# Reordering of the layer-0 gate evacuation, the second-norm squares and sums, the first-group low-part order, and the prompt transposes

A Trainium2 kernel in raw Bass, reviewed for correctness before it was run.

## The reference

~~~python
import jax, jax.numpy as jnp
from jax import lax
import numpy as np
D_MODEL = 1024
BATCH = 1
SEQ = 512
DEPTH = 2
DEC_BATCH = 1
DEC_SEQ = 64
PAST_LEN = 1024
CHUNK = 64
MIX = D_MODEL
A_HEADS = 8
A_KV_HEADS = 2
A_HEAD_DIM = (MIX // 2) // A_HEADS
WINDOW = 128
WINDOW_CHUNKS = WINDOW // CHUNK
ROPE_THETA = 500000.0
ROPE_DIM = A_HEAD_DIM // 4
M_HEADS = 4
M_HEAD_DIM = (MIX // 2) // M_HEADS
D_FF = 4 * D_MODEL
NORM_EPS = 1e-6
NEG = -1e30
A_Q = A_HEADS * A_HEAD_DIM
A_KV = A_KV_HEADS * A_HEAD_DIM
M_W = M_HEADS * M_HEAD_DIM
IN_COLS = A_Q + 2 * A_KV + 4 * M_W + 2 * M_HEADS
kernel_name = 'hymba_mlstm_swa_sink_streaming_step'
def rmsnorm(x, g):
    xf = x.astype(jnp.float32)
    r = lax.rsqrt(jnp.mean(xf * xf, axis=-1, keepdims=True) + NORM_EPS)
    return (xf * r * g.astype(jnp.float32)).astype(x.dtype)
def partial_rotary(x, pos):
    half = ROPE_DIM // 2
    inv = ROPE_THETA ** (-(jnp.arange(half, dtype=jnp.float32) * 2.0 / ROPE_DIM))
    ang = pos[:, None] * inv[None, :]
    cos = jnp.cos(ang)[None, :, None, :]
    sin = jnp.sin(ang)[None, :, None, :]
    xf = x.astype(jnp.float32)
    x1 = xf[..., :half]
    x2 = xf[..., half:ROPE_DIM]
    out = jnp.concatenate([x1 * cos - x2 * sin, x2 * cos + x1 * sin, xf[..., ROPE_DIM:]], axis=-1)
    return out.astype(x.dtype)
def sink_attention(q, k, v, valid, sink):
    B, N, Lq, H, d = q.shape
    G = k.shape[3]
    R = H // G
    qf = q.astype(jnp.float32).reshape(B, N, Lq, G, R, d)
    s = jnp.einsum('bnqgrd,bnkgd->bngrqk', qf, k.astype(jnp.float32)) * (d ** -0.5)
    s = jnp.where(valid[None, :, None, None, None, :], s, NEG)
    sk = sink.astype(jnp.float32).reshape(1, 1, G, R, 1, 1)
    mx = jnp.maximum(jnp.max(s, axis=-1, keepdims=True), sk)
    p = jnp.exp(s - mx)
    p = p / (jnp.sum(p, axis=-1, keepdims=True) + jnp.exp(sk - mx))
    o = jnp.einsum('bngrqk,bnkgd->bnqgrd', p, v.astype(jnp.float32))
    return o.reshape(B, N, Lq, H * d)
def banded_prompt_attention(q, k, v, sink):
    B, T, H, d = q.shape
    NC = T // CHUNK
    P = WINDOW_CHUNKS * CHUNK
    pad = ((0, 0), (P, 0), (0, 0), (0, 0))
    kc = jnp.pad(k, pad).reshape(B, NC + WINDOW_CHUNKS, CHUNK, A_KV_HEADS, d)
    vc = jnp.pad(v, pad).reshape(B, NC + WINDOW_CHUNKS, CHUNK, A_KV_HEADS, d)
    kb = jnp.concatenate([kc[:, j:j + NC] for j in range(WINDOW_CHUNKS + 1)], axis=2)
    vb = jnp.concatenate([vc[:, j:j + NC] for j in range(WINDOW_CHUNKS + 1)], axis=2)
    key_pos = (jnp.arange(NC)[:, None] - WINDOW_CHUNKS) * CHUNK + jnp.arange((WINDOW_CHUNKS + 1) * CHUNK)[None, :]
    valid = key_pos >= 0
    o = sink_attention(q.reshape(B, NC, CHUNK, H, d), kb, vb, valid, sink)
    return o.reshape(B, T, H * d)
def sample_attention(q, k_new, v_new, k_cache, v_cache, sink):
    B, S, H, d = q.shape
    kk = jnp.concatenate([k_cache.astype(k_new.dtype), k_new], axis=1)[:, None]
    vv = jnp.concatenate([v_cache.astype(v_new.dtype), v_new], axis=1)[:, None]
    valid = jnp.ones((1, kk.shape[2]), dtype=bool)
    o = sink_attention(q[:, None], kk, vv, valid, sink)
    return o.reshape(B, S, H * d)
def mlstm_chunkwise(q, k, v, ig, lf, C0, n0, m0, L):
    B, T, H, d = q.shape
    NC = T // L
    def blk(a):
        return a.astype(jnp.float32).reshape(B, NC, L, H, d).transpose(1, 0, 3, 2, 4)
    def gblk(a):
        return a.astype(jnp.float32).reshape(B, NC, L, H).transpose(1, 0, 3, 2)
    causal = jnp.tril(jnp.ones((L, L), dtype=bool))
    def step(carry, xs):
        C, n, m = carry
        qc, kc, vc, ic, fc = xs
        b = jnp.cumsum(fc, axis=-1)
        D = b[..., :, None] - b[..., None, :] + ic[..., None, :]
        D = jnp.where(causal, D, NEG)
        inter = b + m[..., None]
        mt = jnp.maximum(inter, jnp.max(D, axis=-1))
        S = jnp.einsum('bhtd,bhsd->bhts', qc, kc) * jnp.exp(D - mt[..., None])
        w_inter = jnp.exp(inter - mt)
        num = jnp.einsum('bhts,bhsd->bhtd', S, vc) + w_inter[..., None] * jnp.einsum('bhvk,bhtk->bhtv', C, qc)
        den = jnp.sum(S, axis=-1) + w_inter * jnp.einsum('bhk,bhtk->bht', n, qc)
        h = num / jnp.maximum(jnp.abs(den), jnp.exp(-mt))[..., None]
        mL = mt[..., -1]
        ws = jnp.exp(b[..., -1:] - b + ic - mL[..., None])
        decay = jnp.exp(b[..., -1] + m - mL)
        C_new = decay[..., None, None] * C + jnp.einsum('bhs,bhsv,bhsk->bhvk', ws, vc, kc)
        n_new = decay[..., None] * n + jnp.einsum('bhs,bhsk->bhk', ws, kc)
        return (C_new, n_new, mL), h
    carry0 = (C0.astype(jnp.float32), n0.astype(jnp.float32), m0.astype(jnp.float32))
    (C, n, m), hs = lax.scan(step, carry0, (blk(q), blk(k), blk(v), gblk(ig), gblk(lf)))
    h = hs.transpose(1, 0, 3, 2, 4).reshape(B, T, H, d)
    return h, C, n, m
def layer(x, pos, C0, n0, m0, k_cache, v_cache, chunk_len,
          g1, w_in, gate_b, sink, mnorm_g, w_out, g2, w_up, w_down):
    B, T, _ = x.shape
    h = rmsnorm(x, g1)
    z = h @ w_in
    sizes = [A_Q, A_KV, A_KV, M_W, M_W, M_W, M_W, M_HEADS]
    idx = [int(s) for s in np.cumsum(sizes)]
    aq, ak, av, mq, mk, mv, mo, mi, mf = jnp.split(z, idx, axis=-1)
    aq = partial_rotary(aq.reshape(B, T, A_HEADS, A_HEAD_DIM), pos)
    ak = partial_rotary(ak.reshape(B, T, A_KV_HEADS, A_HEAD_DIM), pos)
    av = av.reshape(B, T, A_KV_HEADS, A_HEAD_DIM)
    if k_cache is None:
        attn = banded_prompt_attention(aq, ak, av, sink)
        k_rows = ak[:, -WINDOW:]
        v_rows = av[:, -WINDOW:]
    else:
        attn = sample_attention(aq, ak, av, k_cache, v_cache, sink)
        k_rows = ak
        v_rows = av
    gb = gate_b.astype(jnp.float32)
    ig = mi.astype(jnp.float32) + gb[:M_HEADS]
    lf = jax.nn.log_sigmoid(mf.astype(jnp.float32) + gb[M_HEADS:])
    hm, C, n, m = mlstm_chunkwise(
        mq.reshape(B, T, M_HEADS, M_HEAD_DIM),
        mk.reshape(B, T, M_HEADS, M_HEAD_DIM) * (M_HEAD_DIM ** -0.5),
        mv.reshape(B, T, M_HEADS, M_HEAD_DIM),
        ig, lf, C0, n0, m0, chunk_len)
    hm = rmsnorm(hm, mnorm_g.reshape(M_HEADS, M_HEAD_DIM)).reshape(B, T, M_W)
    hm = hm * jax.nn.sigmoid(mo.astype(jnp.float32))
    mix = jnp.concatenate([attn.astype(x.dtype), hm.astype(x.dtype)], axis=-1)
    x = x + mix @ w_out
    u = rmsnorm(x, g2) @ w_up
    x = x + jnp.square(jax.nn.relu(u)) @ w_down
    return x, k_rows, v_rows, C, n, m
def setup_inputs(seed: int = 0) -> dict:
    key = jax.random.key(seed)
    ks = jax.random.split(key, 20)
    f32 = jnp.float32
    nrm = lambda k, s: jax.random.normal(k, s, dtype=f32)
    gate_b = jnp.concatenate([
        0.1 * nrm(ks[9], (DEPTH, M_HEADS)),
        jnp.linspace(3.0, 6.0, M_HEADS, dtype=f32)[None, :] + 0.1 * nrm(ks[10], (DEPTH, M_HEADS))], axis=-1)
    return {
        'x_prompt': nrm(ks[0], (BATCH, SEQ, D_MODEL)),
        'x_sample': nrm(ks[1], (DEC_BATCH, DEC_SEQ, D_MODEL)),
        'cache_k': nrm(ks[2], (DEPTH, DEC_BATCH, WINDOW, A_KV_HEADS, A_HEAD_DIM)),
        'cache_v': nrm(ks[3], (DEPTH, DEC_BATCH, WINDOW, A_KV_HEADS, A_HEAD_DIM)),
        'state_C': 0.1 * nrm(ks[4], (DEPTH, DEC_BATCH, M_HEADS, M_HEAD_DIM, M_HEAD_DIM)),
        'state_n': 0.1 * nrm(ks[5], (DEPTH, DEC_BATCH, M_HEADS, M_HEAD_DIM)),
        'state_m': 0.5 * nrm(ks[6], (DEPTH, DEC_BATCH, M_HEADS)),
        'norm1_g': 1.0 + 0.02 * nrm(ks[7], (DEPTH, D_MODEL)),
        'w_in': nrm(ks[8], (DEPTH, D_MODEL, IN_COLS)) * D_MODEL ** -0.5,
        'gate_b': gate_b,
        'attn_sink': 0.5 * nrm(ks[11], (DEPTH, A_HEADS)),
        'mnorm_g': 1.0 + 0.02 * nrm(ks[12], (DEPTH, M_W)),
        'w_out': nrm(ks[13], (DEPTH, MIX, D_MODEL)) * MIX ** -0.5,
        'norm2_g': 1.0 + 0.02 * nrm(ks[14], (DEPTH, D_MODEL)),
        'w_up': nrm(ks[15], (DEPTH, D_MODEL, D_FF)) * D_MODEL ** -0.5,
        'w_down': nrm(ks[16], (DEPTH, D_FF, D_MODEL)) * D_FF ** -0.5,
        'final_g': 1.0 + 0.02 * nrm(ks[17], (D_MODEL,)),
    }
def reference(x_prompt, x_sample, cache_k, cache_v, state_C, state_n, state_m,
              norm1_g, w_in, gate_b, attn_sink, mnorm_g, w_out, norm2_g, w_up, w_down, final_g):
    Bp, T, _ = x_prompt.shape
    Bs, S, _ = x_sample.shape
    pos_p = jnp.arange(T, dtype=jnp.float32)
    pos_s = jnp.arange(S, dtype=jnp.float32) + float(PAST_LEN)
    zC = jnp.zeros((Bp, M_HEADS, M_HEAD_DIM, M_HEAD_DIM), jnp.float32)
    zn = jnp.zeros((Bp, M_HEADS, M_HEAD_DIM), jnp.float32)
    zm = jnp.zeros((Bp, M_HEADS), jnp.float32)
    yp, ys = x_prompt, x_sample
    pk, pv, pC, pn, pm = [], [], [], [], []
    sk, sv, sC, sn, sm = [], [], [], [], []
    for l in range(DEPTH):
        w = (norm1_g[l], w_in[l], gate_b[l], attn_sink[l], mnorm_g[l], w_out[l], norm2_g[l], w_up[l], w_down[l])
        yp, k_r, v_r, C, n, m = layer(yp, pos_p, zC, zn, zm, None, None, CHUNK, *w)
        pk.append(k_r); pv.append(v_r); pC.append(C); pn.append(n); pm.append(m)
        ys, k_r, v_r, C, n, m = layer(ys, pos_s, state_C[l], state_n[l], state_m[l], cache_k[l], cache_v[l], S, *w)
        sk.append(k_r); sv.append(v_r); sC.append(C); sn.append(n); sm.append(m)
    y_prompt = rmsnorm(yp, final_g)
    y_sample = rmsnorm(ys, final_g)
    return (y_prompt, y_sample,
            jnp.stack(pk), jnp.stack(pv), jnp.stack(pC), jnp.stack(pn), jnp.stack(pm),
            jnp.stack(sk), jnp.stack(sv), jnp.stack(sC), jnp.stack(sn), jnp.stack(sm))
_drawn_inputs = setup_inputs
def setup_inputs(seed=0):
    import zlib
    import numpy as np
    out = dict(_drawn_inputs(seed))
    spreads = {}
    factors = {'attn_sink': 8.0, 'mnorm_g': 5.29, 'final_g': 8.245, 'norm2_g': 2.972}
    for name, (base, spread) in spreads.items():
        noise = np.random.default_rng([zlib.crc32(name.encode()), seed]).standard_normal(out[name].shape)
        drawn = base * np.exp(spread * noise) if base else spread * noise
        out[name] = __import__('jax').numpy.asarray(drawn.astype(out[name].dtype))
    for name, factor in factors.items():
        out[name] = (out[name] * factor).astype(out[name].dtype)
    return out
~~~

## The kernel before

This version passed the check below.

Parts that the change does not touch are left out, as marked.

~~~python
from contextlib import ExitStack
import concourse.bass as bass
from concourse import mybir
F32 = mybir.dt.float32
F32R = mybir.dt.float32r
ALU = mybir.AluOpType
ACT = mybir.ActivationFunctionType
AX = mybir.AxisListType
P = 128
DM = 1024
KT = DM // P
SEQ, DEC = 512, 64
T = SEQ + DEC
HALF = T // 2
DEPTH = 2
L = 64
NC = T // L
SAMPLE = NC - 1
NP = (NC + 1) // 2
WIN = 128
AH, AG, AD = 8, 2, 64
AJ = AH // AG
MH, MD = 4, 128
AQ, AKV, MW = AH * AD, AG * AD, MH * MD
COL_K, COL_V = AQ, AQ + AKV
COL_MQ = AQ + 2 * AKV
COL_MK, COL_MV, COL_MO = COL_MQ + MW, COL_MQ + 2 * MW, COL_MQ + 3 * MW
COL_GATE = COL_MQ + 4 * MW
GATE_AT = P - 2 * MH
FF = 4 * DM
GROUPS = FF // DM
EPS = 1e-6
A_SCALE = float(AD) ** -0.5
K_SCALE = float(MD) ** -0.5
ROPE_DIM = AD // 4
E_TOP, E_LOW = 1e30, 1e-36
PAST = 1024
S_GATE = 0
S_AK, S_AV = 1, 2
S_AQ = 3
S_MK, S_MQ, S_MO, S_MV = 7, 11, 15, 19
S_WOA, S_WOM = 23, 27
S_MLP = 31
SLOTS = S_MLP + GROUPS * KT
TILES = SLOTS + 8
PAIRS = (S_MLP + 1) // 2 + GROUPS * KT
UP = GROUPS * KT // 2
C_ID, C_ONE, C_COS, C_SIN = 0, 128, 256, 832
C_R = 1408
R_SEL, R_ROW, R_NEG, R_ID = 0, 1024, 1536, 2048
R_COLS = 2176
# ... lines 52 to 77 left out
S_FILL = 6
A_FILL = (9, 3, 1)
P_FILL = (2, 2)
M_FILL = (2, 2, 2)
M_LAST = (2, 1, 0)
def hymba_step(nc, inputs, outs):
# ... lines 84 to 86 left out
    with ExitStack() as ctx:
        def sem(name):
            return ctx.enter_context(nc.semaphore(name))
# ... lines 90 to 182 left out
        psum = ctx.enter_context(nc.psum_tensor("psum", [P, 8, 512], F32))
# ... lines 184 to 301 left out
        def _(sp):
# ... lines 303 to 306 left out
            def load_x(q):
                rows2, cols = slice(q % 2 * 2, q % 2 * 2 + 2), slice(q // 2 * 512, (q // 2 + 1) * 512)
                sp.dma_start(xp[:, rows2, cols], x_prompt[0, q % 2 * 2 * P:(q % 2 + 1) * 2 * P, cols].rearrange(
                    "(t p) c -> p t c", p=P)).then_inc(s_xin[q], 16)
            load_x(0)
            load_x(1)
# ... lines 313 to 371 left out
        def _(pool):
            chain = [0]
            def link(ins):
                chain[0] += 1
                ins.then_inc(s_pool, 1)
                pool.wait_ge(s_pool, chain[0])
            def squares(n):
                if n:
                    pool.wait_ge(s_ss, n)
# ... lines 381 to 405 left out
        def _(act):
# ... lines 407 to 411 left out
            A = nc.scalar.activation
            zf = z[:, :, :].rearrange("p a t -> p (a t)")
            def split(g):
                if g >= SLOTS * DEPTH:
                    return
# ... lines 417 to 419 left out
                if g >= 2:
                    act.wait_ge(s_tile, end_tile(g - 2))
                if s == 0:
                    act.wait_ge(s_gz, 2)
# ... lines 424 to 441 left out
            def rms_of(n):
# ... lines 443 to 445 left out
                A(tmp[1][:], rms[:], ACT.Square, scale=0.5 ** 0.5)
                A(two(tmp[0][:]), psum[:, 4:6, 0:HALF], ACT.Identity, bias=eps_col, scale=1.0 / DM).then_inc(s_r0, 1)
            nc.scalar.preload_act_table_set("natural_log_exp_and_others")
            graw = zf[0:56, 5 * DM:5 * DM + P]
# ... lines 450 to 460 left out
            def copy_x(k):
                act.wait_ge(s_xT, 2 + k)
                A(x[:, k, 0:SEQ], psum[:, k, :], ACT.Copy).then_inc(s_x0a, 1)
                act.wait_ge(s_x0a, k // 2 + 1)
# ... lines 465 to 476 left out
            split(1)
            act.wait_ge(s_xT, KT + 1)
            for k in range(4, KT):
                A(z[:, 2 + k - 4, :], x[:, k, :], ACT.Square).then_inc(s_sqa, 1)
            act.wait_ge(s_rc, 16)
            A(rconst[:], rstage[:], ACT.Copy).then_inc(s_rcon, 1)
            for l in range(DEPTH):
                g0 = SLOTS * l
                def load_side():
                    if l == 0:
                        act.wait_ge(s_xT, KT + 1)
                    act.dma_start(z[:, 0:2, :].rearrange("p a t -> p (a t)"), const[:, C_COS:C_COS + 2 * T]).then_inc(s_tab, 16)
                    if l:
# ... lines 490 to 518 left out
                def fill(kind, c, i):
                    for s in slots_done(kind, c, i):
                        split(g0 + s + 2)
                        if S_MO <= s < S_MV:
                            act.wait_ge(s_evac, TILES * l + s + 1)
                            A(z[:, 12 + s - S_MO, :], z[:, 12 + s - S_MO, :], ACT.Exp, scale=-1.0).then_inc(s_moe, 1)
                fill("s", 0, 0)
# ... lines 526 to 600 left out
                for w, (co, no) in enumerate(((p_C, p_n), (s_C, s_n))):
                    act.dma_start(co[l, 0].rearrange("h v k -> v h k"),
                                  cout[:, w, :].rearrange("p (h k) -> p h k", h=MH)).then_inc(s_cno, 16)
                    act.dma_start(no[l, 0], kout[0:MH, w, :]).then_inc(s_cno, 16)
                slot_m, tile_m = g0 + S_MLP, TILES * l + S_MLP + 8
                bank_c = 2 * ((tile_m + 1) % 2)
                def up_hi_raw(g, pi):
# ... lines 608 to 629 left out
                    act.wait_ge(s_pr, 7 * u + 7)
                    A(mix[:, 1, 0:HALF], psum[:, 6 + pi % 2, 0:HALF], ACT.Relu, scale=-1.0).then_inc(s_fa, 1)
                    A(mix[:, 1, HALF:T], mix[:, 1, HALF:T], ACT.Relu, scale=-1.0).then_inc(s_od, 1)
                    act.wait_ge(s_fa, u + 3)
                    act.wait_ge(s_od, 2 * u + 1)
                    A(mix[:, 1, :], mix[:, 1, :], ACT.Square).then_inc(s_od, 1)
                    act.wait_ge(s_od, 2 * u + 2)
                    A(hid_h[:, 2 * pi + 1, :], mix[:, 1, :], ACT.Copy).then_inc(s_hidh, 1)
                def plain_hi(i):
                    act.wait_ge(*up_loaded(l, 0, 0))
                    A(w_tile(w_hi, slot_m + i), tile_raw(i), ACT.Copy).then_inc(s_uh, 2)
                def plain_relu(i, free):
                    A(two(mix[:, i, :]), acc[(tile_m + i) % 2], ACT.Relu).then_inc(free, 1)
                def plain_rest(i, free, step):
                    u = UP * l
                    act.wait_ge(free, u + 3)
                    A(mix[:, i, :], mix[:, i, :], ACT.Square).then_inc(step, 2)
                    act.wait_ge(step, 2 * u + 2)
                    A(hid_h[:, i, :], mix[:, i, :], ACT.Copy).then_inc(s_hidh, 1)
                def first_pair():
                    u = UP * l
                    round_sums(l, 6, 2)
                    act.wait_ge(s_pr, 7 * u + 3)
                    act.wait_ge(s_tl, 5 * l + 2)
                    act.wait_ge(s_tf, 7 * (l + 1))
                    plain_relu(0, s_fd)
                    up_hi_raw(0, 1)
                    plain_rest(0, s_fd, s_ev)
                    act.wait_ge(s_pr, 7 * u + 4)
                    up_hi_s34(u + 1)
                    round_sums(l, 7, 3)
                    A(small[:, 5:6], eps_col, ACT.Copy).then_inc(s_snap, 4)
                    act.wait_ge(s_pr, 7 * u + 7)
                    up_hi_s21(u + 1, 4)
                def squares(k):
                    if k >= 3:
                        act.wait_ge(s_sa, 6 * l + k - 2)
                    A((ssum, rms, sqr)[0 if k == 0 else 1 + k % 2][:], x[:, k, :], ACT.Square).then_inc(s_sq, 1)
                def group(g, first=False, last=False):
                    if first:
                        first_pair()
                    for pi in range(int(first), 4):
                        u = UP * l + 4 * g + pi
# ... lines 673 to 676 left out
                        up_hi_a22(pi)
                        if first and pi == 1:
                            plain_relu(1, s_fc)
                            plain_rest(1, s_fc, s_od)
                        elif pi:
                            odd_tile(u - 1, pi - 1)
                        act.wait_ge(s_pr, 7 * u + 2)
                        if pi < 3:
                            up_hi_raw(g, pi + 1)
                        else:
                            down_hi(g, 0)
                        act.wait_ge(s_pr, 7 * u + 3)
                        act.wait_ge(s_fc, u + 2)
                        A(snap[:, 1, :], bank_a, ACT.Copy).then_inc(s_snap, 1)
                        act.wait_ge(s_pr, 7 * u + 4)
                        act.wait_ge(s_c22, u + 1)
                        A(snap[:, 2, :], psum[:, bank_c + pi % 2, 0:HALF], ACT.Copy).then_inc(s_snap, 1)
                        if first and pi < 3:
                            up_hi_s34(u + 1)
                        elif pi < 3:
                            up_hi_s21(u + 1)
                        elif not first:
                            down_hi(g, 1)
                        if first:
                            for k in range(3 * pi - 3, min(3 * pi, KT)):
                                squares(k)
                        act.wait_ge(s_pr, 7 * u + 5)
                        A(snap[:, 3, :], bank_a, ACT.Copy).then_inc(s_snap, 1)
                        if first or pi < 3:
                            act.wait_ge(s_pr, 7 * u + 6)
                        if first and pi < 3:
                            up_hi_s21(u + 1, 4)
                        elif pi < 3:
                            up_hi_s34(u + 1)
                        elif first:
                            down_hi(g, 1)
                        even_tile(u, pi)
                    odd_tile(UP * l + 4 * g + 3, 3)
                    if first:
                        act.wait_ge(s_hid, 8 * GROUPS * l + 8)
                        rms_of(2 * l + 1)
                    for i in range(KT):
                        act.wait_ge(s_tile, tile_m + 8 * g + i + 1)
                        if i < 6:
                            down_hi(g, i + 2)
                        elif last:
                            split(g0 + SLOTS + i - 6)
                        elif i == 6:
                            up_hi_raw(g + 1, 0)
                        else:
                            up_hi_s21(UP * l + 4 * g + 4)
                            up_hi_s34(UP * l + 4 * g + 4)
                        if last and l < DEPTH - 1:
                            norm_tile(2 * l + 2, i)
                        elif last:
                            act.wait_ge(*x_ready(2 * DEPTH, i))
                            A(xg[:, i, :], x[:, i, :], ACT.Copy, scale=gain(2 * DEPTH, i)).then_inc(s_xg, 1)
                n = 2 * l + 1
                split(g0 + S_WOM + 2)
                for k in range(4):
                    norm_tile(n, k)
                    whole_tile(n, k)
                    if k == 1:
                        split(g0 + S_WOM + 3)
                round_sums(l, 1, 0)
                act.wait_ge(s_tile, end_tile(slot_m - 2))
                plain_hi(0)
                norm_tile(n, 4)
# ... lines 745 to 749 left out
                whole_tile(n, 6)
                act.wait_ge(s_tile, end_tile(slot_m - 1))
                plain_hi(1)
                norm_tile(n, 7)
# ... lines 754 to 778 left out
        def _(dve):
# ... lines 780 to 784 left out
            V = nc.vector
            f = lambda ap: ap.bitcast(F32)
            def split(g):
                if g >= SLOTS * DEPTH:
                    return
# ... lines 790 to 820 left out
            for b in (bcr, ncr, acl):
                link(V.memset(f(b[:]), 0.0))
            dve.wait_ge(s_xT, 1)
            V.tensor_copy(x[:, :, SEQ:T], psum[:, 7, :].rearrange("p (k t) -> p k t", k=KT)).then_inc(s_xs, 1)
            def copy_x(k):
                dve.wait_ge(s_xT, 2 + k)
                V.tensor_copy(x[:, k, 0:SEQ], psum[:, k, :]).then_inc(s_x0, 1)
            dve.wait_ge(s_gnT, 1)
# ... lines 829 to 835 left out
            dve.wait_ge(s_gz, 2)
            split(0)
            for k in range(1, 4):
                norm_tile(0, k)
# ... lines 840 to 850 left out
            for k in range(4, KT):
                norm_tile(0, k)
            split(1)
            add_squares(4, KT)
            dve.wait_ge(s_sink, 1)
            link(V.tensor_scalar(small[:, 16:24], small[:, 8:16], -1.0, None, ALU.mult))
            rotated = [0]
            def rotary(l, s, out):
                t = TILES * l + tile_of(s)
                src = acc[t % 2]
                dve.wait_ge(s_tile, t + 1)
                if rotated[0]:
                    dve.wait_ge(s_rot, rotated[0])
                rotated[0] += 1
                mask = list(range(32))
                for i in range(ROPE_DIM // 2):
                    mask[i], mask[i + ROPE_DIM // 2] = i + ROPE_DIM // 2, i
                link(V.stream_shuffle(two(tmp[0][:]), src, mask))
                V.tensor_tensor(two(tmp[1][:]), src, two(z[:, 0, :]), ALU.mult).then_inc(s_evac, 1)
                link(V.tensor_tensor(tmp[0][:], tmp[0][:], z[:, 1, :], ALU.mult))
                dve.wait_ge(s_evac, t + 1)
                V.tensor_tensor(out, tmp[0][:], tmp[1][:], ALU.add).then_inc(s_rot, 1)
            for l in range(DEPTH):
                g0, t0 = SLOTS * l, TILES * l
                def plain(s, out, scale=None):
                    t = t0 + tile_of(s)
                    dve.wait_ge(s_tile, t + 1)
                    if scale is None:
                        return V.tensor_tensor(two(out), acc[t % 2], two(rms[:]), ALU.mult).then_inc(s_evac, 1)
                    return V.scalar_tensor_tensor(two(out), acc[t % 2], scale, two(rms[:]), ALU.mult, ALU.mult).then_inc(s_evac, 1)
                def add_x(t, m):
                    dve.wait_ge(s_tile, t + 1)
                    V.tensor_tensor(two(x[:, m, :]), two(x[:, m, :]), acc[t % 2], ALU.add).then_inc(s_evac, 1)
                split(g0 + 2)
                rms_of(2 * l)
                dve.wait_ge(s_tile, t0 + 1)
                a0 = acc[t0 % 2]
                V.tensor_tensor(two(row(0)), a0[0:MH], two(rms[0:MH, :]), ALU.mult)
                V.tensor_tensor(two(row(1, 1)), a0[32:32 + MH], two(rms[32:32 + MH, :]), ALU.mult).then_inc(s_evac, 1)
                dve.wait_ge(s_tab, 16 * (l + 1))
                V.tensor_tensor(z[:, 0, :], z[:, 0, :], rms[:], ALU.mult)
                link(V.tensor_tensor(z[:, 1, :], z[:, 1, :], rms[:], ALU.mult))
                rotary(l, S_AK, kT[:])
                split(g0 + 3)
                link(V.tensor_scalar(row(4, 1), row(1, 1), bf_c[l], 0.0, ALU.add, ALU.min))
                V.tensor_scalar(row(0), row(0), bi_c[l], None, ALU.add)
                V.memset(row(5), 1.0).then_inc(s_gf, 1)
                plain(S_AV, vT[:])
                split(g0 + 4)
                for j in range(AJ):
                    rotary(l, S_AQ + j, qT[:, j, :])
                    split(g0 + S_AQ + j + 2)
                by_pair = lambda r: (r[:, 0:SEQ].rearrange("p (c t) -> p c t", c=NP - 1),
                                     r[:, SEQ:T].rearrange("p (c t) -> p c t", c=1))
                last_of = lambda v: v[:, :, v.shape[2] - 1:v.shape[2]]
                col = lambda i: tuple(g9[0:MH, 16 * i + a:16 * i + b].rearrange("p (c o) -> p c o", o=1)
                                      for a, b in ((0, NP - 1), (NP - 1, NP)))
                def gates_sums():
                    dve.wait_ge(s_gf, l + 1)
                    for v in by_pair(row(5)):
                        ins = V.memset(v[:, :, 0:1], 0.0)
                    link(ins)
                    dve.wait_ge(s_g1, l + 1)
                    link(V.tensor_tensor(row(1), row(4, 1), row(3, 1), ALU.subtract))
                    link(V.tensor_tensor_scan(row(2), row(5), row(1), 0.0, ALU.mult, ALU.add))
                    link(V.tensor_tensor(row(3), row(0), row(2), ALU.subtract))
                def gates_maxima():
                    link(V.memset(row(4), 0.0))
                    link(V.tensor_copy(by_pair(row(4))[0][:, 1:, 0:1], last_of(by_pair(row(2))[0])[:, 0:NP - 2]))
                    link(V.tensor_tensor_scan(row(6)[:, 0:SEQ], row(4)[:, 0:SEQ], row(3)[:, 0:SEQ], 0.0, ALU.add, ALU.max))
                    link(V.tensor_tensor_scan(row(6)[:, SEQ:T], row(4)[:, SEQ:T], row(3)[:, SEQ:T], ms_c[l], ALU.add, ALU.max))
                def gates_exponents():
                    if l:
# ... lines 924 to 941 left out
                def gates_parts():
                    dve.wait_ge(s_g3, l + 1)
                    link(V.tensor_scalar(row(1, 2), row(1, 2), EPS, E_TOP, ALU.mult, ALU.min))
                    link(V.tensor_scalar(bcr[64:64 + MH, :], row(1, 2), E_LOW, None, ALU.max))
                    V.scalar_tensor_tensor(bcr[96:96 + MH, :], row(1, 2), E_LOW, f(bcr[64:64 + MH, :]), ALU.max, ALU.subtract)
                    link(V.tensor_copy(bcr[0:MH, :], row(7)))
                    V.tensor_tensor(bcr[32:32 + MH, :], row(7), f(bcr[0:MH, :]), ALU.subtract)
# ... lines 949 to 982 left out
                for c in range(NC):
# ... lines 984 to 989 left out
                    link(ins)
                    V.scalar_tensor_tensor(att_s[:, 4:8], att_s[:, 0:4], -A_SCALE, nsink_c[l], ALU.mult, ALU.min).then_inc(s_neg, 1)
                    dve.wait_ge(s_neg, a + 1)
                    V.tensor_tensor(att_s[:, 12:16], att_s[:, 4:8], sink_c[l], ALU.add).then_inc(s_sn, 1)
# ... lines 994 to 1064 left out
                for p in range(NP):
# ... lines 1066 to 1073 left out
                    dve.wait_ge(s_em, a + 1)
                    V.tensor_tensor(dsq[:, :, 0:r], dsq[:, :, 0:r], ch(5, p), ALU.max).then_inc(s_mx, 1)
                    fill("m", p, 1)
                    dve.wait_ge(s_ssm, a + 1)
# ... lines 1078 to 1105 left out
                def up_lo_s34(u, n=3):
                    dve.wait_ge(s_uh, 4 * u + n)
                    V.tensor_tensor(xl[:, 0:4, HALF:HALF + 2 * P], s34[:], f(xh[:, 0:4, HALF:HALF + 2 * P]),
                                    ALU.subtract).then_inc(s_uw, 1)
                def up_lo_a22(u, pi):
                    dve.wait_ge(s_uh, 4 * u + 4)
                    V.tensor_tensor(w6_l[:], raw_of(pi)[:, 4:8, P:2 * P], f(w6_h[:]), ALU.subtract).then_inc(s_uw, 1)
                def up_sums(g, pi, v, swapped=False):
                    u, raw = UP * l + 4 * g + pi, raw_of(pi)
                    a11, a12, a21, a22 = (raw[:, 4 * j:4 * j + 4, i * P:(i + 1) * P] for i in range(2) for j in range(2))
                    dve.wait_ge(*up_loaded(l, g, pi))
                    if not (l == 0 and pi == 0 and v == UP * l):
                        dve.wait_ge(s_uw, 4 * u - 1)
                    s1, s2, s3, s4 = s21[:, 1], s21[:, 0], s34[:, :, 0:P], s34[:, :, P:2 * P]
# ... lines 1120 to 1131 left out
                def hid_low(g, k):
                    dve.wait_ge(s_hidh, hid0 + 8 * g + k + 1)
                    V.tensor_tensor(hid_l[:, k, :], mix[:, k % 2, :], f(hid_h[:, k, :]), ALU.subtract).then_inc(s_hid, 1)
                def add_square(k):
                    dve.wait_ge(s_sq, KT * l + k + 1)
                    if k > 1:
                        dve.wait_ge(s_sa, 6 * l + k - 1)
                    V.tensor_tensor(ssum[:], ssum[:], (rms, sqr)[k % 2][:], ALU.add).then_inc(s_sum if k == KT - 1 else s_sa, 1)
                def sum_rounded(b, n, lo=0, hi=4):
                    dve.wait_ge(s_th, 5 * l + n)
# ... lines 1142 to 1152 left out
                    plain_lo(1)
                    sum_rounded(1, 3, 2, 4)
                    dve.wait_ge(s_xn, KT * (l + 1))
                    V.tensor_tensor(tf[:, 2], xn[1][:, :, HALF:T], xn[0][:, :, HALF:T], ALU.subtract).then_inc(s_tf, 1)
                    V.tensor_tensor(tf[:, 3], t2f, xn[1][:, :, 0:HALF], ALU.subtract).then_inc(s_tf, 1)
                    V.memset(small[:, 1:2], 0.0).then_inc(s_fa, 1)
                    V.memset(small[:, 4:5], 0.0).then_inc(s_c22, 1)
                    V.memset(small[:, 6:7], 0.0).then_inc(s_su, 4)
                    dve.wait_ge(s_cno, 16 * 4 * (l + 1))
                    up_sums(0, 1, u + 1, True)
                    up_lo_raw(u + 1, 1)
                    up_lo_s34(u + 1, 2)
                    sum_rounded(0, 1)
                    sum_rounded(2, 4)
                    up_lo_s21(u + 1, 3)
                    sum_rounded(3, 5)
                def group(g, first=False, last=False):
                    if first:
                        first_pair()
                    for pi in range(int(first), 4):
                        u = UP * l + 4 * g + pi
                        if pi < 3:
                            up_sums(g, pi + 1, u + 1, first)
                        up_lo_a22(u, pi)
                        if pi:
                            hid_low(g, 2 * pi - 2)
                        dve.wait_ge(s_pr, 7 * u + 2)
                        dve.wait_ge(s_snap, 4 * u + 1)
                        if pi:
                            dve.wait_ge(s_hid, hid0 + 8 * g + 2 * pi - 1)
                        else:
                            dve.wait_ge(s_evac, tile_m + 8 * g)
                        V.tensor_tensor(mix[:, 0, 0:HALF], psum[:, bank_d + pi % 2, 0:HALF], snap[:, 0, :], ALU.add).then_inc(s_fd, 1)
                        if pi:
                            hid_low(g, 2 * pi - 1)
                        if pi < 3:
                            up_lo_raw(u + 1, pi + 1)
                            if first:
                                up_lo_s34(u + 1, 2)
                            else:
                                up_lo_s21(u + 1)
                        else:
                            down_lo(g, 0)
                            if not first:
                                down_lo(g, 1)
                        if first:
                            for k in range(max(3 * pi - 3, 1), min(3 * pi, KT)):
                                add_square(k)
                        dve.wait_ge(s_snap, 4 * u + 4)
                        if pi:
                            dve.wait_ge(s_hid, hid0 + 8 * g + 2 * pi)
                        V.tensor_tensor(mix[:, 1, HALF:T], snap[:, 3, :], snap[:, 2, :], ALU.add).then_inc(s_c22, 1)
                        dve.wait_ge(s_pr, 7 * u + 6)
                        V.tensor_tensor(mix[:, 0, HALF:T], psum[:, bank_c + pi % 2, 0:HALF], snap[:, 1, :], ALU.add).then_inc(s_fc, 1)
                        if first and pi < 3:
                            up_lo_s21(u + 1, 3)
                        elif pi < 3:
                            up_lo_s34(u + 1)
                        elif first:
                            down_lo(g, 1)
                    hid_low(g, 6)
                    hid_low(g, 7)
                    if first:
                        rms_of(2 * l + 1)
                    for i in range(KT):
                        t = tile_m + 8 * g + i
                        dve.wait_ge(s_tile, t + 1)
                        if i:
                            dve.wait_ge(s_evac, t)
                        else:
                            dve.wait_ge(s_hid, hid0 + 8 * g + 8)
                        V.tensor_tensor(two(tmp[0][:]), acc[(tile_m + i) % 2], two(rms[:]), ALU.mult).then_inc(s_dm, 1)
                        dve.wait_ge(s_dm, 8 * GROUPS * l + 8 * g + i + 1)
                        V.tensor_tensor(x[:, i, :], x[:, i, :], tmp[0][:], ALU.add).then_inc(s_evac, 1)
                        if i < 6:
                            down_lo(g, i + 2)
                        elif last:
                            split(g0 + SLOTS + i - 6)
                        elif i == 6:
                            up_lo_raw(UP * l + 4 * g + 4, 0)
                        else:
                            up_lo_s21(UP * l + 4 * g + 4)
                            up_lo_s34(UP * l + 4 * g + 4)
                        if i == 5 and not last:
                            up_sums(g + 1, 0, None)
                        if last and l < DEPTH - 1:
                            norm_tile(2 * l + 2, i)
                def add_wom(k):
                    add_x(t0 + tile_of(S_WOM) + k, k)
                def second_sum(k):
                    V.scalar_tensor_tensor(t2f[:, k, :], x[:, 4 + k, HALF:T], gain(n, 4 + k), tf[:, 0, k, :],
# ... lines 1244 to 1246 left out
                add_wom(1)
                split(g0 + S_WOM + 2)
                norm_tile(n, 0)
                norm_tile(n, 1)
                add_wom(2)
                add_wom(3)
                split(g0 + S_WOM + 3)
                norm_tile(n, 2)
                norm_tile(n, 3)
# ... lines 1256 to 1259 left out
                dve.wait_ge(s_tf, 7 * l + 1)
                dve.wait_ge(s_evac, t0 + tile_of(S_WOM) + 6)
                second_sum(0)
                second_sum(1)
# ... lines 1264 to 1266 left out
                add_wom(6)
                dve.wait_ge(s_evac, t0 + tile_of(S_WOM) + 7)
                second_sum(2)
                sum_rounded(1, 2, 0, 2)
                norm_tile(n, 6)
                add_wom(7)
                dve.wait_ge(s_evac, t0 + tile_of(S_WOM) + 8)
                second_sum(3)
                norm_tile(n, 7)
# ... lines 1276 to 1278 left out
                group(GROUPS - 1, last=True)
            dve.wait_ge(s_evac, TILES * DEPTH)
            V.tensor_tensor(last_sq[:], x[:, KT - 1, :], x[:, KT - 1, :], ALU.mult).then_inc(s_lsq, 1)
            dve.wait_ge(s_r0, 2 * DEPTH + 1)
# ... lines 1283 to 1292 left out
        def _(pe):
            M = nc.tensor.matmul
            TR = nc.tensor.transpose
            zf = z[:, :, :].rearrange("p a t -> p (a t)")
            def products(t, lhs, k, first, last, hi_mov, lo_mov):
                ins = None
                for n, (w, mov) in enumerate(((w_hi, hi_mov), (w_hi, lo_mov), (w_lo, hi_mov))):
                    for a in range(2):
                        ins = M(acc[t % 2][:, a, :], lhs(w), mov[:, k, a * HALF:(a + 1) * HALF],
                                start=first and n == 0, stop=last and n == 2)
                return ins
            def sum_squares(n):
                pe.wait_ge(s_sum, n + 1)
# ... lines 1306 to 1311 left out
            def unit(l, u):
# ... lines 1313 to 1325 left out
                else:
# ... lines 1327 to 1330 left out
                    kk = k + (4 if s >= S_WOM else 0)
                if first and t >= 2:
                    pe.wait_ge(s_evac, t - 1)
                ins = products(t, lhs, kk, first, last, *mov)
                if last:
                    ins.then_inc(s_tile, 1)
            def wom_first(l):
                g, t = SLOTS * l + S_WOM, TILES * l + tile_of(S_WOM)
                pe.wait_ge(s_lo, g + 1)
                pe.wait_ge(s_evac, t - 1)
                for a in range(2):
                    pe.wait_ge(s_hmd, NP * (l + 1) if a else NP * l + -(-HALF // P))
                    for k in range(4):
                        lhs = lambda w: w[:, g % 2, k * 2 * P:k * 2 * P + P]
                        for n, (w, mov) in enumerate(((w_hi, hid_h), (w_hi, hid_l), (w_lo, hid_h))):
                            ins = M(acc[t % 2][:, a, :], lhs(w), mov[:, 4 + k, a * HALF:(a + 1) * HALF],
                                    start=k == 0 and n == 0, stop=k == 3 and n == 2)
                ins.then_inc(s_tile, 1)
            def fill(l, kind, c, i):
                for u in range(*fills[kind, c, i]):
                    unit(l, u)
            pe.wait_ge(s_const, 16)
            pe.wait_ge(s_xsin, 16)
            for k in range(KT):
                ins = TR(psum[:, 7, k * DEC:(k + 1) * DEC], zf[0:DEC, 4 * DM + k * P:4 * DM + (k + 1) * P], ident[0:DEC, 0:DEC])
            ins.then_inc(s_xT, 1)
            def turn_gains():
                pe.wait_ge(s_par, 6 * 16)
                sraw = zf[0:1, 5 * DM + P:5 * DM + P + DEPTH * AH].rearrange("o (n b) -> o b n", b=2)
                for b in range(2):
                    M(psum[b * L:(b + 1) * L, 6, 56:64], ones[0:1, 0:L], sraw[:, b, :], start=True, stop=True)
                TR(psum[:, 6, 0:56], zf[0:56, 5 * DM:5 * DM + P], ident[0:56, 0:56]).then_inc(s_gnT, 1)
            def turn_x(half):
                for t in range(4):
                    if half == 0 and t == 2:
                        turn_gains()
                    if t % 2 == 0:
                        pe.wait_ge(s_xin[2 * half + t // 2], 16)
                    for k in range(4 * half, 4 * half + 4):
                        ins = TR(psum[:, k, t * P:(t + 1) * P], zf[:, t * DM + k * P:t * DM + (k + 1) * P], ident)
                        if t == 3:
                            ins.then_inc(s_xT, 1)
            turn_x(0)
            pe.wait_ge(s_x0, 1)
            pe.wait_ge(s_x0a, 1)
            for l in range(DEPTH):
                for u in range(8):
                    unit(l, u)
                    if l == 0 and u == 1:
                        pe.wait_ge(s_gain, 2)
                        pe.wait_ge(s_sink, 1)
                        pe.wait_ge(s_xs, 1)
                        turn_x(1)
                        pe.wait_ge(s_x0, 2)
                        pe.wait_ge(s_x0a, 2)
                for u in range(8, 8 * S_MK):
                    if u == (8 if l else 12):
                        sum_squares(2 * l)
                    unit(l, u)
                pe.wait_ge(s_rot, 5 * l + 1)
                pe.wait_ge(s_evac, TILES * l + S_AV + 1)
                pe.wait_ge(s_cl, 16 * 3 * (l + 1))
                pe.wait_ge(s_rms, 2 * l + 1)
# ... lines 1394 to 1405 left out
                for c in range(NC):
# ... lines 1407 to 1438 left out
                    if old:
                        pe.wait_ge(s_pt1, n_pt1(l, c) + 1)
                        older = vcache[:] if c == SAMPLE else vwin[:, max(c - 2, 0), :]
                        for g in range(AG):
                            ins = M(o4[g * AD:(g + 1) * AD], older[:, g * AD:(g + 1) * AD], of_group(pT1, g), start=True, stop=nk == WIN)
# ... lines 1444 to 1473 left out
                def token_major(p, tile, signal):
# ... lines 1475 to 1477 left out
                    ins.then_inc(signal, 1)
                pe.wait_ge(s_evac, TILES * l + S_MO)
                pe.wait_ge(s_rcon, 1)
                scores(0)
# ... lines 1482 to 1484 left out
                pe.wait_ge(s_kev, NP * l + 1)
                pe.wait_ge(s_evac, TILES * l + S_WOA)
                token_major(0, 8, s_tv)
                fill(l, "p", 0, 1)
# ... lines 1489 to 1549 left out
                def up_pair(g, pi, first=False, swapped=False):
# ... lines 1551 to 1573 left out
                    if pi < 2:
                        pe.wait_ge(s_evac, tile_m + 8 * g - 1)
                    product(d, lambda k: whole(k, wa, 1), lambda k: block_x(k, 1, 0), True)
                    pe.wait_ge(s_uw, 4 * u + 2)
# ... lines 1578 to 1582 left out
                    if pi < 2:
                        pe.wait_ge(s_evac, tile_m + 8 * g)
                    if first:
                        pe.wait_ge(s_tl, 5 * l + 3)
# ... lines 1587 to 1599 left out
                def down_tile(g, i):
                    pe.wait_ge(s_lo, slot_m + 8 * g + i + 1)
                    if i >= 2:
                        pe.wait_ge(s_evac, tile_m + 8 * g + i - 1)
                    elif i:
                        pe.wait_ge(s_fc, UP * l + 4 * g + 6)
                    else:
                        pe.wait_ge(s_fd, UP * l + 4 * g + 6)
                    for k in range(KT):
# ... lines 1609 to 1611 left out
                        ins = products(tile_m + i, lhs, k, k == 0, k == KT - 1, hid_h, hid_l)
                    ins.then_inc(s_tile, 1)
                def plain_pair():
                    u = UP * l
                    for i in range(2):
                        pe.wait_ge(s_uw, 4 * u + 2 * i + 2)
                        pe.wait_ge(s_evac, tile_m - 1 + i)
                        for k in range(KT):
                            if i == 0:
# ... lines 1621 to 1632 left out
                with pe.Fori(1, GROUPS) as g:
                    for pi in range(4):
                        up_pair(g, pi)
                    for i in range(KT):
                        down_tile(g, i)
            def turn(t, half, bank):
                m = P if t < 4 else DEC
                for k in range(4):
                    ins = TR(psum[0:m, bank, k * P:(k + 1) * P], xg[:, half * 4 + k, t * P:t * P + m], ident)
                ins.then_inc(s_yt, 1)
            def add_sums(squares, first):
                for t in range(4):
                    M(psum[:, 1, t:t + 1], squares[:, t * P:(t + 1) * P], ones[:, 0:1], start=first and t == 0, stop=not first,
# ... lines 1646 to 1650 left out
            pe.wait_ge(s_sum, 2 * DEPTH + 1)
            pe.wait_ge(s_evac, TILES * DEPTH - 1)
            add_sums(ssum, True)
            pe.wait_ge(s_xg, 4)
# ... lines 1655 to 1660 left out
            pe.wait_ge(s_xg, KT)
            pe.wait_ge(s_evac, TILES * DEPTH)
            turn(0, 1, 0)
            turn(1, 1, 2)
# ... lines 1665 to 1673 left out
_INS = ["x_prompt", "x_sample", "cache_k", "cache_v", "state_C", "state_n", "state_m", "norm1_g", "w_in", "gate_b",
        "attn_sink", "mnorm_g", "w_out", "norm2_g", "w_up", "w_down", "final_g"]
_OUTS = [(1, SEQ, DM), (1, DEC, DM)] + [(DEPTH, 1, WIN, AG, AD)] * 2 + [
    (DEPTH, 1, MH, MD, MD), (DEPTH, 1, MH, MD), (DEPTH, 1, MH)] + [(DEPTH, 1, DEC, AG, AD)] * 2 + [
    (DEPTH, 1, MH, MD, MD), (DEPTH, 1, MH, MD), (DEPTH, 1, MH)]
def kernel(**inputs):
# ... lines 1680 to 1685 left out
    ins = [nc.dram_tensor(name, a.shape, F32, kind="ExternalInput").ap() for name, a in arrays.items()]
    outs = [nc.dram_tensor(f"out_{i}", shape, F32, kind="ExternalOutput").ap() for i, shape in enumerate(_OUTS)]
# ... lines 1688 to 1691 left out
~~~

## The change

The change shortens waits at the start of the kernel and in the first MLP group. In layer 0 the raw gate tile is copied out of PSUM at once, so its banks are freed before the norm is known. The scaling by `rms` then follows the first key rotation. The second norm's squares and their sums move to slots where ScalarE and VectorE have slack, the A22 low part is formed before the next pair's sums, and the prompt transposes finish column by column so that copies can start sooner.

~~~diff
--- before.py
+++ after.py
@@ -647,8 +647,10 @@
                     act.wait_ge(step, 2 * u + 2)
                     A(hid_h[:, i, :], mix[:, i, :], ACT.Copy).then_inc(s_hidh, 1)
                 def first_pair():
                     u = UP * l
+                    for k in range(3):
+                        squares(k)
                     round_sums(l, 6, 2)
                     act.wait_ge(s_pr, 7 * u + 3)
                     act.wait_ge(s_tl, 5 * l + 2)
                     act.wait_ge(s_tf, 7 * (l + 1))
@@ -697,9 +699,9 @@
                             up_hi_s21(u + 1)
                         elif not first:
                             down_hi(g, 1)
                         if first:
-                            for k in range(3 * pi - 3, min(3 * pi, KT)):
+                            for k in range(*((3, 3), (3, 5), (5, KT))[pi - 1]):
                                 squares(k)
                         act.wait_ge(s_pr, 7 * u + 5)
                         A(snap[:, 3, :], bank_a, ACT.Copy).then_inc(s_snap, 1)
                         if first or pi < 3:
@@ -880,19 +882,35 @@
                     return V.scalar_tensor_tensor(two(out), acc[t % 2], scale, two(rms[:]), ALU.mult, ALU.mult).then_inc(s_evac, 1)
                 def add_x(t, m):
                     dve.wait_ge(s_tile, t + 1)
                     V.tensor_tensor(two(x[:, m, :]), two(x[:, m, :]), acc[t % 2], ALU.add).then_inc(s_evac, 1)
+                a0 = acc[t0 % 2]
+                if l == 0:
+                    dve.wait_ge(s_tile, t0 + 1)
+                    V.tensor_copy(two(z[0:32 + MH, 8, :]), a0[0:32 + MH]).then_inc(s_evac, 1)
                 split(g0 + 2)
                 rms_of(2 * l)
-                dve.wait_ge(s_tile, t0 + 1)
-                a0 = acc[t0 % 2]
-                V.tensor_tensor(two(row(0)), a0[0:MH], two(rms[0:MH, :]), ALU.mult)
-                V.tensor_tensor(two(row(1, 1)), a0[32:32 + MH], two(rms[32:32 + MH, :]), ALU.mult).then_inc(s_evac, 1)
+                def gates_scaled():
+                    if l == 0:
+                        dve.wait_ge(s_evac, t0 + 1)
+                        V.tensor_tensor(row(1, 1), row(0, 1), rms[32:32 + MH, :], ALU.mult)
+                        V.tensor_tensor(row(0), row(0), rms[0:MH, :], ALU.mult)
+                    else:
+                        dve.wait_ge(s_tile, t0 + 1)
+                        V.tensor_tensor(two(row(0)), a0[0:MH], two(rms[0:MH, :]), ALU.mult)
+                        V.tensor_tensor(two(row(1, 1)), a0[32:32 + MH], two(rms[32:32 + MH, :]), ALU.mult).then_inc(s_evac, 1)
+                if l:
+                    gates_scaled()
+                else:
+                    split(g0 + 3)
                 dve.wait_ge(s_tab, 16 * (l + 1))
                 V.tensor_tensor(z[:, 0, :], z[:, 0, :], rms[:], ALU.mult)
                 link(V.tensor_tensor(z[:, 1, :], z[:, 1, :], rms[:], ALU.mult))
                 rotary(l, S_AK, kT[:])
-                split(g0 + 3)
+                if l:
+                    split(g0 + 3)
+                else:
+                    gates_scaled()
                 link(V.tensor_scalar(row(4, 1), row(1, 1), bf_c[l], 0.0, ALU.add, ALU.min))
                 V.tensor_scalar(row(0), row(0), bi_c[l], None, ALU.add)
                 V.memset(row(5), 1.0).then_inc(s_gf, 1)
                 plain(S_AV, vT[:])
@@ -1170,11 +1188,14 @@
                     if first:
                         first_pair()
                     for pi in range(int(first), 4):
                         u = UP * l + 4 * g + pi
+                        if first:
+                            up_lo_a22(u, pi)
                         if pi < 3:
                             up_sums(g, pi + 1, u + 1, first)
-                        up_lo_a22(u, pi)
+                        if not first:
+                            up_lo_a22(u, pi)
                         if pi:
                             hid_low(g, 2 * pi - 2)
                         dve.wait_ge(s_pr, 7 * u + 2)
                         dve.wait_ge(s_snap, 4 * u + 1)
@@ -1194,10 +1215,10 @@
                         else:
                             down_lo(g, 0)
                             if not first:
                                 down_lo(g, 1)
-                        if first:
-                            for k in range(max(3 * pi - 3, 1), min(3 * pi, KT)):
+                        if first and pi == 3:
+                            for k in range(5, KT):
                                 add_square(k)
                         dve.wait_ge(s_snap, 4 * u + 4)
                         if pi:
                             dve.wait_ge(s_hid, hid0 + 8 * g + 2 * pi)
@@ -1205,8 +1226,10 @@
                         dve.wait_ge(s_pr, 7 * u + 6)
                         V.tensor_tensor(mix[:, 0, HALF:T], psum[:, bank_c + pi % 2, 0:HALF], snap[:, 1, :], ALU.add).then_inc(s_fc, 1)
                         if first and pi < 3:
                             up_lo_s21(u + 1, 3)
+                            add_square(2 * pi - 1)
+                            add_square(2 * pi)
                         elif pi < 3:
                             up_lo_s34(u + 1)
                         elif first:
                             down_lo(g, 1)
@@ -1360,17 +1383,20 @@
                 for b in range(2):
                     M(psum[b * L:(b + 1) * L, 6, 56:64], ones[0:1, 0:L], sraw[:, b, :], start=True, stop=True)
                 TR(psum[:, 6, 0:56], zf[0:56, 5 * DM:5 * DM + P], ident[0:56, 0:56]).then_inc(s_gnT, 1)
             def turn_x(half):
-                for t in range(4):
-                    if half == 0 and t == 2:
-                        turn_gains()
-                    if t % 2 == 0:
-                        pe.wait_ge(s_xin[2 * half + t // 2], 16)
-                    for k in range(4 * half, 4 * half + 4):
+                def column(k, tiles):
+                    for t in tiles:
                         ins = TR(psum[:, k, t * P:(t + 1) * P], zf[:, t * DM + k * P:t * DM + (k + 1) * P], ident)
-                        if t == 3:
-                            ins.then_inc(s_xT, 1)
+                    return ins
+                pe.wait_ge(s_xin[2 * half], 16)
+                if half == 0:
+                    for k in range(4):
+                        column(k, (0, 1))
+                    turn_gains()
+                pe.wait_ge(s_xin[2 * half + 1], 16)
+                for k in range(4 * half, 4 * half + 4):
+                    column(k, (2, 3) if half == 0 else range(4)).then_inc(s_xT, 1)
             turn_x(0)
             pe.wait_ge(s_x0, 1)
             pe.wait_ge(s_x0a, 1)
             for l in range(DEPTH):
~~~

## The check

The check is the build for the chip, then a run in the instruction-level simulator with its race detector on. The run must end, and the outputs must be finite and agree with the reference within bounds. The ways it can end:

A. it passes
B. a data race: two accesses to the same memory (SBUF, PSUM or DRAM) that nothing orders, a PSUM bank conflict among them
C. a semaphore race: a wait that different increments can meet, or an increment or clear that is not ordered with a wait and can change what the wait sees
D. deadlock or hang: instructions wait on each other for ever, whether the build finds the cycle, the simulator stops, or the run times out
E. NaN or inf turns up in an output or on the way
F. wrong values: finite, but they differ from the reference by more than the check allows
G. a read of memory that was never written or still holds another tile's data, or an access out of bounds
H. the build refuses the kernel: no space, an operand or instruction that the hardware rules do not allow, or a check of the builder such as low-precision accumulation
I. the chip stops the program with an error

## The review, before the run

**Prompt transposes.** `turn_x` still waits for both `s_xin` parts of its half. It increments `s_xT` once per column, after that column's t=3 transpose. The counts stay at 1, then 2..5, then 6..9, so `copy_x`'s `2 + k` and the `KT + 1` waits hold. A bank is not written after its increment. Banks 6 and 7 are still guarded by `s_gain`, `s_sink` and `s_xs`. Safe.

**Squares.** `squares(0..2)` write `ssum`, `sqr` and `rms` with no wait. ScalarE has already passed the `norm_tile` waits on the last w_out tiles. VectorE's earlier `rms` reads precede those evacuations, so the visible uses are ordered. Any aliasing of `sqr` lies in code not shown.
- `first_pair` and the range tuple together yield 3+0+2+3 = 8 squares.
- The sums are k=1,2 at pi=1, k=3,4 at pi=2 and k=5..7 at pi=3, seven in all.
- `squares(3)` and `squares(4)` need `s_sa` at 6l+1 and 6l+2, both posted at the end of VectorE's pi=1.
- `squares(7)` needs 6l+5 from `add_square(5)`, which needs `squares(5)` but no later square.
- There is no cycle, and `s_sum` still comes from k=7.

**A22 before `up_sums`.** `up_sums` for pair u+1 waits for `s_uw` at 4u+3. Doing a22 first only raises `s_uw` to 4u+4. ScalarE's `up_hi_a22(pi)` precedes its use of the next pair's sums, so no visible cycle arises.

**Gate copy.**
- The products write all 128 partitions of `acc`, so `a0[0:32 + MH]` is initialised, with the unused weight columns apparently zeroed behind `s_gz`.
- The copy's target, `z[0:36, 8, :]`, covers staging columns 4608..5183. The transposes of sample rows and gains finished there before `s_tile` reached 1, and `turn_x(1)` reads only below 4096.
- `row(0)` appears to be index 8 of `z`; the definition is not shown.
- `s_evac` still gets exactly one increment for the gate tile. `gates_scaled` waits for it before reading the copy back.

**Earlier `split(g0 + 3)`.** It needs tile 1, which needs weights 0 and 1 and no evacuation. No deadlock appears.

**Least trusted place: the layer-0 `gates_scaled` in its new position.** It issues `V.tensor_tensor(row(1, 1), row(0, 1), ...)` and then `V.tensor_tensor(row(0), row(0), ...)`. Neither increments a semaphore. The next statement is `link(V.tensor_scalar(row(4, 1), row(1, 1), bf_c[l], 0.0, ALU.add, ALU.min))`, which reads `row(1, 1)`. `link` waits only after its own instruction, so it does not protect this read.

Before the change, the scaling was followed by `link(V.tensor_tensor(z[:, 1, :], ...))` and a full `rotary`. The waits on those later instructions also covered both gate writes. Layer 1 keeps that order. Layer 0 now performs its rotation before the scaling, so those waits lie on the wrong side. The `s_evac` wait covers only the raw copy.

The second half is safe. `row(0)` is read by the bias `tensor_scalar` after the `link`, whose completion follows the earlier in-order writes.

One instruction does stand between the write and read of `row(1, 1)`. The Trainium skill's "VectorE: DVE Perf Modes" reports that an intervening op removed the stale read in its measurement. That is not an ordering a race detector need credit. The surrounding code never relies on it:
- `rotary` links the shuffle although another op stands before the read of `tmp[0]`.
- The MLP evacuation waits for `s_evac` before overwriting `tmp[0]` although `down_lo` stands between.

The values may well come out right, but the read after write on four partitions, 576 columns, has no semaphore.

**Numerics.** The gate product is only stored before scaling, in fp32. The summation order of the squares is unchanged.

Chances: A 0.21, B 0.66, C 0.02, D 0.04, E 0.01, F 0.02, G 0.02, H 0.02, I 0.00.

Forecast: B.

## The result

The version failed with a data race.

~~~text
RaceCondition: Single-core race (core 0)
READ(z_57) without proper synchronization with prior op WRITE(z_57) which is DVE instruction #47, but this READ is only synchronized with DVE instructions through #45.
Prior Instruction I-2841 : DVE TensorTensor wait:S[s_evac]>=1 out=[dt.float32@z_57_set+300096:[[9216, 4], [1, 576]]] in=[dt.float32@z_57_set+299520:[[9216, 4], [1, 576]], dt.float32@rms_65_set+18432:[[576, 4], [1, 576]]] op=AluOpType.mult 
Current Instruction I-2843 : DVE TensorScalarPtr out=[dt.float32@z_57_set+301824:[[9216, 4], [1, 576]]] in=[dt.float32@z_57_set+300096:[[9216, 4], [1, 576]], dt.float32@small_85_set+2072:[[64, 4], [1, 1]], 0] op0=AluOpType.add reverse0=False op1=AluOpType.min reverse1=False apply_transpose=False is_tensor_scalar_addr=False is_scalar_tensor_tensor=False is_tensor_tensor_scan=False negate_second_output=False  update:S[s_dve]++1
~~~

## The repair

A later version passed the same check. Against the failing version:

~~~diff
--- before.py
+++ after.py
@@ -887,19 +887,19 @@
                 if l == 0:
                     dve.wait_ge(s_tile, t0 + 1)
                     V.tensor_copy(two(z[0:32 + MH, 8, :]), a0[0:32 + MH]).then_inc(s_evac, 1)
                 split(g0 + 2)
                 rms_of(2 * l)
                 def gates_scaled():
                     if l == 0:
                         dve.wait_ge(s_evac, t0 + 1)
                         V.tensor_tensor(row(1, 1), row(0, 1), rms[32:32 + MH, :], ALU.mult)
-                        V.tensor_tensor(row(0), row(0), rms[0:MH, :], ALU.mult)
+                        link(V.tensor_tensor(row(0), row(0), rms[0:MH, :], ALU.mult))
                     else:
                         dve.wait_ge(s_tile, t0 + 1)
                         V.tensor_tensor(two(row(0)), a0[0:MH], two(rms[0:MH, :]), ALU.mult)
                         V.tensor_tensor(two(row(1, 1)), a0[32:32 + MH], two(rms[32:32 + MH, :]), ALU.mult).then_inc(s_evac, 1)
                 if l:
                     gates_scaled()
                 else:
                     split(g0 + 3)
                 dve.wait_ge(s_tab, 16 * (l + 1))
~~~

## Why

The fault is in the layer-0 branch of `gates_scaled` and in where the change now calls it. The branch issues `V.tensor_tensor(row(1, 1), row(0, 1), rms[32:32 + MH, :], ALU.mult)`, then `V.tensor_tensor(row(0), row(0), rms[0:MH, :], ALU.mult)`. Neither instruction increments a semaphore. The next statement, `link(V.tensor_scalar(row(4, 1), row(1, 1), bf_c[l], 0.0, ALU.add, ALU.min))`, reads what the first one wrote. A `link` makes VectorE wait after its own instruction, so this one comes too late for that read.

The offsets in the message identify the operands. One partition of `z` is 9216 elements, sixteen blocks of 576.
- 299520 = 32·9216 + 8·576, the source `row(0, 1)`, where the raw gate copy left its second part.
- 300096 = 32·9216 + 9·576, which is `row(1, 1)`.
- 301824 = 32·9216 + 12·576, which is `row(4, 1)`.

The wait `S[s_evac]>=1` is `dve.wait_ge(s_evac, t0 + 1)` with `t0` = 0. I-2841 is therefore the first scaling in layer 0, and I-2843 is the linked `tensor_scalar`. I-2842 between them matches the scaling of `row(0)`.

The instruction counts fit as well. The write is DVE instruction #47. The two instructions before it come from the end of `rotary`: the linked product into `tmp[0]`, then the add that increments `s_rot`. Nothing waits for that add before the gate scaling. Read this way, #45 is the linked product, #46 the add, #47 and #48 the two scalings and #49 the reader. VectorE has waited through #45 only. The `s_evac` wait adds nothing here, because it concerns the earlier raw copy.

Before the change, the scaling came first. `link(V.tensor_tensor(z[:, 1, :], z[:, 1, :], rms[:], ALU.mult))` and the links in `rotary` then stood between it and the read, and waiting for them covered the scaling too. Layer 1 keeps that order. In layer 0 the rotation now comes before the scaling, so the waits that used to cover it have already passed.

The repair changes one line: `link(V.tensor_tensor(row(0), row(0), rms[0:MH, :], ALU.mult))`. VectorE now increments `s_dve` when that second scaling completes, and waits for it before the `tensor_scalar` issues. The checker counts synchronisation through an instruction number, so waiting through the second scaling includes the first. This puts a real wait between write and read; it does not merely hide the report.

The other half of the gate was already ordered. `V.tensor_scalar(row(0), row(0), bi_c[l], None, ALU.add)` comes after the linked `tensor_scalar`, and that wait includes the `row(0)` scaling.

The repair leaves the transposes, the squares and their sums, the A22 order and the early raw copy as they were. The later version passed with them, so none of them fails this check. Whether the racing run would have given wrong numbers is not settled, because it stopped at the report.

## On a chip

Harm on a chip is not shown and looks unlikely. The Trainium skill's page "VectorE: DVE Perf Modes" says program order alone does not make a same-engine read after write safe, but in its measurement one intervening Vector instruction, as here, removed the stale read. By that page's model the reader would also be held until earlier Vector instructions finish, since it starts in quadrant 1 after an instruction that read quadrant 0; no chip run is shown.

## The review in hindsight

The review forecast B and named the exact pair that the tool reported. The deciding step was to ask which wait covers the write of `row(1, 1)` once the rotation has moved ahead of it: "`link` waits only after its own instruction, so it does not protect this read." It then compared the old order, where the linked table product and `rotary` came after the scaling.

It also separated what a chip measurement suggests from what a checker accepts. The instruction between write and read tempted towards a pass. The review closed that by noting that `rotary` links its shuffle although another instruction stands before the read of `tmp[0]`.

Its judgement that the `row(0)` half was safe agrees with the repair, which leaves the bias lines alone. Its guess that `row(0)` is index 8 of `z` is confirmed by the offset 299520. No real flaw affects the verdict.

## What to carry to other kernels

When an instruction moves later in an engine's stream, list the waits that used to stand between it and its reader, and check which still come after it. Here no wait between the scaling and its reader covered it in the new order; in the old order, waits placed on later instructions for other data had done so. A helper that waits after its own instruction orders the instructions that follow, never that instruction's own inputs. An unrelated Vector instruction between write and read did not count as synchronisation for the race detector.
